# A change to a kernel

A Trainium2 kernel in Tile for eight cores. Each change is traced through the code before it is run; then its result is given, and at the end why.

## The inputs

From the reference program:

~~~python
D_MODEL = 1024
BATCH = 1
SEQ = 512
DEPTH = 1
HEAD_DIM = 64
A_Q_HEADS = 6
A_KV_HEADS = 2
A_GROUPS = A_Q_HEADS // A_KV_HEADS
B_Q_HEADS = 6
B_KV_HEADS = 2
B_GROUPS = B_Q_HEADS // B_KV_HEADS
M_HEADS = 4
N_MEM = 256
GRID_W = 64
Q_BLOCK = 128
WINDOW = 128
ROPE_THETA = 10000.0
N_BRANCHES = 3
N_EXPERTS = 32
TOP_K = 4
D_EXPERT = D_MODEL
SWIGLU_ALPHA = 1.702
SWIGLU_LIMIT = 7.0
MOE_BLOCK = 128
EPS = 1e-6
A_Q = A_Q_HEADS * HEAD_DIM
A_KV = A_KV_HEADS * HEAD_DIM
B_Q = B_Q_HEADS * HEAD_DIM
B_KV = B_KV_HEADS * HEAD_DIM
M_Q = M_HEADS * HEAD_DIM
GATE_W = N_BRANCHES * D_MODEL
IN_WIDTH = A_Q + 2 * A_KV + B_Q + 2 * B_KV + M_Q + GATE_W
kernel_name = "hybrid_gated_gqa_window_memory_moe_encoder"
_drawn_inputs = setup_float32
def setup_float32(seed: int = 0) -> dict:
    key = jax.random.key(0)
    ks = jax.random.split(key, 24)
    f32 = jnp.float32
    w = lambda k, shape, fan_in: jax.random.normal(k, shape, f32) * fan_in ** -0.5
    gain = lambda k, shape: 1.0 + 0.02 * jax.random.normal(k, shape, f32)
    small = lambda k, shape, sc: sc * jax.random.normal(k, shape, f32)
    L = DEPTH
    return {
        "x": jax.random.normal(ks[0], (BATCH, SEQ, D_MODEL), f32),
        "mem": jax.random.normal(ks[1], (BATCH, N_MEM, D_MODEL), f32),
        "norm_mix": gain(ks[2], (L, D_MODEL)),
        "w_in": w(ks[3], (L, D_MODEL, IN_WIDTH), D_MODEL),
        "q_norm_a": gain(ks[4], (L, HEAD_DIM)),
        "k_norm_a": gain(ks[5], (L, HEAD_DIM)),
        "sink_b": small(ks[6], (L, B_Q_HEADS), 0.5),
        "norm_mem": gain(ks[7], (L, D_MODEL)),
        "w_mem_kv": w(ks[8], (L, D_MODEL, 2 * M_Q), D_MODEL),
        "w_branch_a": w(ks[9], (L, A_Q, D_MODEL), A_Q),
        "w_branch_b": w(ks[10], (L, B_Q, D_MODEL), B_Q),
        "w_branch_m": w(ks[11], (L, M_Q, D_MODEL), M_Q),
        "w_out": w(ks[12], (L, D_MODEL, D_MODEL), D_MODEL),
        "norm_ffn": gain(ks[13], (L, D_MODEL)),
        "w_router": w(ks[14], (L, D_MODEL, N_EXPERTS), D_MODEL),
        "b_router": small(ks[15], (L, N_EXPERTS), 0.01),
        "w_gate_up": w(ks[16], (L, N_EXPERTS, D_MODEL, 2 * D_EXPERT), D_MODEL),
        "b_gate_up": small(ks[17], (L, N_EXPERTS, 2 * D_EXPERT), 0.02),
        "w_down": w(ks[18], (L, N_EXPERTS, D_EXPERT, D_MODEL), D_EXPERT),
        "b_down": small(ks[19], (L, N_EXPERTS, D_MODEL), 0.02),
        "norm_final": gain(ks[20], (D_MODEL,)),
    }
def setup_float32(seed=0):
    import zlib
    import numpy as np
    out = dict(_drawn_inputs(seed))
    spreads = {}
    factors = {'norm_mix': 3.018,
     'q_norm_a': 6.422,
     'k_norm_a': 7.023,
     'sink_b': 61.576,
     'norm_mem': 5.471,
     'b_gate_up': 18.361,
     'b_down': 21.312,
     'norm_final': 8.678,
     'norm_ffn': 4.428,
     'b_router': 6.634}
    for name, (base, spread) in spreads.items():
        noise = np.random.default_rng([zlib.crc32(name.encode()), seed]).standard_normal(out[name].shape)
        drawn = base * np.exp(spread * noise) if base else spread * noise
        out[name] = __import__('jax').numpy.asarray(drawn.astype(out[name].dtype))
    for name, factor in factors.items():
        out[name] = (out[name] * factor).astype(out[name].dtype)
    return out
def setup_inputs():
    return {k: jnp.asarray(v).astype(jnp.bfloat16) for k, v in setup_float32(0).items()}
~~~

## The kernel

This version passes the check below. Parts that the changes do not touch are left out, as marked.

~~~python
import numpy as np
import ml_dtypes
import concourse.bass as bass
from concourse import mybir
BF = mybir.dt.bfloat16
H16 = mybir.dt.float16
F32 = mybir.dt.float32
AF = mybir.ActivationFunctionType
OP = mybir.AluOpType
AX = mybir.AxisListType
GROUPS = [list(range(8))]
EPS = 1e-6
C = 104
def input_shard_spec():
    c8 = ("core_a", "core_b", "hbm")
    return {
        "x": (None, c8, None),
        "w_gate_up": (None, c8, None, None),
        "b_gate_up": (None, c8, None),
        "w_down": (None, c8, None, None),
        "b_down": (None, c8, None),
    }
def _tables():
    s = np.arange(512)
    rows, cols = s // 64, s % 64
    def tab(pos, d):
        inv = np.float32(10000.0) ** (-np.arange(0, d, 2, dtype=np.float32) / np.float32(d))
        ang = pos.astype(np.float32)[:, None] * inv[None, :].astype(np.float32)
        c, sn = np.cos(ang), np.sin(ang)
        return np.concatenate([c, c], 1), np.concatenate([-sn, sn], 1)
    ca1, sa1 = tab(rows, 32)
    ca2, sa2 = tab(cols, 32)
# ... lines 33 to 39 left out
    p = np.arange(128)
    ident = np.eye(128, dtype=np.float32)
    sel = np.zeros((128, 3, 6), np.float32)
    hi = p // 64
# ... lines 44 to 49 left out
    iota = np.tile(np.arange(128, dtype=np.float32), (128, 1))
    e2 = ((p[:, None] % 64) == (p[None, :] % 64)).astype(np.float32)
    h1 = np.concatenate([ident, e2], 1).astype(np.float16)
    h2 = np.concatenate([tri, iota, sel.reshape(128, 18)], 1).astype(np.float16)
    return rope, win, h1, h2
def kernel(tc, ins, outs):
    nc = tc.nc
# ... lines 57 to 65 left out
    def order(b, a, sync=False):
        cls = mybir.DependencyClass.Sync if sync else mybir.DependencyClass.NoSync
        raw = lambda v: v if isinstance(v, mybir.Instruction) else v.ins
        tc.add_manual_dep(raw(b), raw(a).name,
                          mybir.DependencyInfo(cls, mybir.DependencyReason.DATA), reason="order")
    def last_ins():
        return nc.cur_bb.bb.instructions[-1]
    bulk_log = []
    DEPTH = 4
    def bulk(out, in_, free=False):
        ins_ = nc.sync.dma_start(out=out, in_=in_)
        if not free and len(bulk_log) >= DEPTH:
            order(ins_, bulk_log[-DEPTH], sync=True)
        bulk_log.append(ins_)
        return ins_
    with tc.sbuf_pool(name="wp", bufs=10) as wp, tc.sbuf_pool(name="cst", bufs=1) as cp, \
            tc.psum_pool(name="ps", bufs=8) as pp:
        ta_cm = tc.sbuf_pool(name="ta", bufs=1)
        tp = ta_cm.__enter__()
        ap = tp
        def bank(shape, dt=F32):
            return pp.tile(shape, dt, name="bk", tag="bk")
        def wtile():
            return wp.tile([128, 4096], BF, name="w", tag="w")
        warm = cp.tile([128, 1], F32, name="warm")
        nc.vector.memset(warm[:], 0.0)
        x2 = cp.tile([128, 512], BF, name="x2")
        nc.sync.dma_start(out=x2[0:64, :], in_=x[:, 0:512])
        nc.scalar.dma_start(out=x2[64:128, :], in_=x[:, 512:1024])
        h1 = cp.tile([128, 256], H16, name="h1")
        nc.sync.dma_start(out=h1[:], in_=h1_d[:, :])
        ident, e2 = h1[:, 0:128], h1[:, 128:256]
        gmix = ap.tile([128, 512], BF, name="gmix")
        for h in range(2):
            nc.scalar.dma_start(out=gmix[h * 64:(h + 1) * 64, :],
                                in_=ins["norm_mix"][0][h * 512:(h + 1) * 512].unsqueeze(0).broadcast_to([64, 512]))
        wkv_t = wtile()
        wkv = wkv_t[:].rearrange("p (k c) -> p k c", k=8)
        for k4 in range(2):
# ... lines 105 to 108 left out
        rp = ap.tile([128, 128], F32, name="rp")
        nc.sync.dma_start(out=rp[:], in_=rope_d[bass.ds(pid_sp, 1)].rearrange("a p f -> (a p) f"))
        gq = ap.tile([128, 2, 64], BF, name="gq")
        nc.gpsimd.dma_start(out=gq[0:64, 0, :], in_=ins["q_norm_a"][0].unsqueeze(0).broadcast_to([64, 64]))
        nc.gpsimd.dma_start(out=gq[0:64, 1, :], in_=ins["k_norm_a"][0].unsqueeze(0).broadcast_to([64, 64]))
        h2c = cp.tile([128, 274], H16, name="h2c")
        nc.sync.dma_start(out=h2c[:], in_=h2_d[:, :])
        tri, iota, sel = h2c[:, 0:128], h2c[:, 128:256], h2c[:, 256:274]
        wq_t = [wtile() for _ in range(2)]
        wq = [t[:].rearrange("p (k c) -> p k c", k=4) for t in wq_t]
        for (t, a, b) in ((0, 0, 4), (1, 0, 2), (1, 2, 4)):
# ... lines 120 to 123 left out
        win = ap.tile([128, 512], BF, name="win")
# ... lines 125 to 127 left out
        grow = ap.tile([16, 128], BF, name="grow")
        nc.sync.dma_start(out=grow[0:8, :], in_=ins["norm_mem"][0].rearrange("(k p) -> k p", p=128))
        nc.sync.dma_start(out=grow[8:16, :], in_=ins["norm_ffn"][0].rearrange("(k p) -> k p", p=128))
        snk = ap.tile([128, 6], BF, name="snk")
        nc.sync.dma_start(out=snk[:], in_=ins["sink_b"][0].unsqueeze(0).broadcast_to([128, 6]))
        mem = ap.tile([128, 2, 1024], BF, name="mem", tag="m4", bufs=2)
        nc.sync.dma_start(out=mem[:], in_=ins["mem"][0].rearrange("(c p) d -> p c d", p=128))
        wms = ap.tile([128, 8, 64], BF, name="wms")
        nc.sync.dma_start(out=wms[:], in_=ins["w_mem_kv"][0][:, bass.ds(pid_sp * 64, 64)].rearrange("(k p) c -> p k c", p=128))
        wg_t = wtile()
        wg = wg_t[:, 0:3072].rearrange("p (k c) -> p k c", k=8)
        for j in range(2):
            bulk(wg[:, j * 4:j * 4 + 4, :], w_in[j * 512:(j + 1) * 512, bass.ds(pid_sp * 384 + 1536, 384)]
                 .rearrange("(k p) c -> p k c", p=128))
        wb = [wtile() for _ in range(2)]
        wb4 = [t[:].rearrange("p (i n) -> p i n", i=4) for t in wb]
        bulk(wb4[0][:, 3, :], ins["w_branch_m"][0][0:128, :])
# ... lines 145 to 150 left out
        wr = ap.tile([128, 8, 32], BF, name="wr")
        nc.sync.dma_start(out=wr[:], in_=ins["w_router"][0].rearrange("(k p) c -> p k c", p=128))
        wo = [wtile() for _ in range(2)]
        for j in range(4):
            bulk(wo[j // 2][:, (j % 2) * 2048:(j % 2 + 1) * 2048].rearrange("p (k c) -> p k c", k=2),
                 ins["w_out"][0][j * 256:(j + 1) * 256, :].rearrange("(k p) c -> p k c", p=128))
        gffn = cp.tile([128, 512], BF, name="gffn")
        gfin = cp.tile([128, 512], BF, name="gfin")
        for t, v in ((gffn, ins["norm_ffn"][0]), (gfin, ins["norm_final"])):
            for h in range(2):
                nc.sync.dma_start(out=t[h * 64:(h + 1) * 64, :],
                                  in_=v[h * 512:(h + 1) * 512].unsqueeze(0).broadcast_to([64, 512]))
        br = cp.tile([128, 32], BF, name="br")
        nc.sync.dma_start(out=br[:], in_=ins["b_router"][0].unsqueeze(0).broadcast_to([128, 32]))
        bgr = cp.tile([64, 128], BF, name="bgr")
        nc.sync.dma_start(out=bgr[:], in_=ins["b_gate_up"][0].rearrange("e (c f) -> (e c) f", f=128))
        ys = cp.tile([128, 4, 1024], H16, name="ys", tag="big8", bufs=4)
        nc.gpsimd.dma_start(out=ys[C:C + 1].rearrange("p e c -> p (e c)"),
                            in_=ins["b_down"][0].rearrange("(o e) c -> o (e c)", o=1))
        def load_gu(e, q):
            t = wtile()
            src = ins["w_gate_up"][0, e].rearrange("(k p) c -> p k c", p=128)
            for hh in range(4):
                bulk(t[:, hh * 1024:(hh + 1) * 1024].rearrange("p (k c) -> p k c", k=2),
                     src[:, hh * 2:(hh + 1) * 2, q * 512:(q + 1) * 512])
            return t[:].rearrange("p (k c) -> p k c", k=8)
        def load_dn(e, q):
            t = wtile()
            src = ins["w_down"][0, e].rearrange("(k p) c -> p k c", p=128)
            for hh in range(4):
                bulk(t[:, hh * 1024:(hh + 1) * 1024].rearrange("p (k c) -> p k c", k=1),
                     src[:, q * 4 + hh:q * 4 + hh + 1, :])
            return t[:].rearrange("p (k c) -> p k c", k=4)
        hT_all = cp.tile([128, 8, 512], H16, name="hT_all", tag="big8", bufs=4)
        h2a = cp.tile([128, 8, 512], H16, name="h2a", tag="big8", bufs=4)
        kv = ap.tile([128, 8, 256], H16, name="kv")
        gT = ap.tile([128, 8, 192], H16, name="gT")
        Ga = cp.tile([128, 8, 32], H16, name="Ga")
        kmv = ap.tile([128, 8, 128], H16, name="kmv")
        cc_cm = tc.collective(replica_groups=GROUPS, shared_outs=[kv[:], hT_all[:], gT[:], h2a[:], Ga[:], kmv[:]], sems=6)
        cc = cc_cm.__enter__()
        sent = []
        def exchange(i, dst, src, **how):
            cc.remote_dma_broadcast_einops(dst, src, remote_sem=cc.sems[i], **how)
            sent.append(last_ins())
            cc.wait_inc(cc.sems[i], 16, acquire=[dst])
        ET = mybir.EngineType
        ms_cm = tc.manual_schedule(engines={ET.PE, ET.Activation, ET.DVE, ET.Pool})
        ms_cm.__enter__()
        zz = cp.tile([128, 128], BF, name="zz")
# ... lines 201 to 203 left out
        def keep_warm(n, src):
            bw = bank([128, 4, 128])
            for _ in range(n):
                nc.tensor.matmul(bw[:], src[:, 0:128], src[:, 0:128].unsqueeze(1).broadcast_to([128, 4, 128]), start=True, stop=True)
        mhalf = cp.tile([128, 1], F32, name="mhalf")
        nc.vector.memset(mhalf[:], -0.5)
        expo = cp.tile([128, 1], F32, name="expo")
        nc.vector.memset(expo[0:64], -0.5)
        nc.vector.memset(expo[64:128], 0.0)
        m2 = cp.tile([128, 128], F32, name="m2")
        nc.vector.tensor_scalar(out=m2[:], in0=e2, scalar1=1.0 / 1024, scalar2=None, op0=OP.mult)
        identb = ap.tile([128, 128], BF, name="identb")
        nc.vector.tensor_copy(identb[:], ident)
        ones = cp.tile([128, 128], H16, name="ones")
        nc.gpsimd.memset(ones[:], 1.0)
        ident32 = cp.tile([128, 128], F32, name="ident32")
        nc.gpsimd.tensor_copy(ident32[:], ident)
        gsw = ap.tile([128, 2, 64], BF, name="gsw")
        nc.gpsimd.memset(gsw[64:128], 1.0)
        gv, gw = (t[0:64].rearrange("p s (a b c) -> p (s a) b c", a=2, b=2) for t in (gq, gsw))
        for b in range(2):
            nc.gpsimd.tensor_copy(gw[:, :, b, :], gv[:, :, 1 - b, :])
        ct = ap.tile([128, 2, 64], F32, name="ct")
        st = ap.tile([128, 2, 64], F32, name="st")
        def rstd_half(src, name, warm_n=0):
            junk = tp.tile([128, 512], BF, name="junk", tag="junk")
            ss = tp.tile([128, 1], F32, name="ss_" + name)
            nc.scalar.activation(junk[:], src, AF.Square, accum_out=ss[:])
            pm = bank([128, 1])
            nc.tensor.matmul(pm[:], m2[:], ss[:], start=True, stop=True)
            r = tp.tile([128, 1], F32, name="r_" + name)
            nc.vector.tensor_scalar(out=ss[:], in0=pm[:], scalar1=EPS, scalar2=None, op0=OP.add)
            nc.gpsimd.tensor_tensor(out=r[:], in0=ss[:], in1=mhalf[:], op=OP.pow)
            return r
        keep_warm(8, zz[:])
        r1 = rstd_half(x2[:], "x")
        keep_warm(5, zz[:])
        h16 = tp.tile([128, 512], H16, name="h16")
        nc.vector.scalar_tensor_tensor(out=h16[:], in0=x2[:], scalar=r1[:], in1=gmix[:], op0=OP.mult, op1=OP.mult)
        nc.gpsimd.tensor_tensor(out=ct[:], in0=rp[:, 0:64].unsqueeze(1).broadcast_to([128, 2, 64]), in1=gq[:], op=OP.mult)
        nc.gpsimd.tensor_tensor(out=st[:], in0=rp[:, 64:128].unsqueeze(1).broadcast_to([128, 2, 64]), in1=gsw[:], op=OP.mult)
        ph = bank([128, 4, 128], H16)
        for c in range(4):
            nc.tensor.transpose(ph[:, c, :], h16[:, c * 128:(c + 1) * 128], ident)
        hT = ap.tile([128, 8, 64], H16, name="hT")
        nc.vector.tensor_copy(hT[:].rearrange("p (h c) t -> p c h t", h=2), ph[:].rearrange("p c (h t) -> p c h t", h=2))
        def swapped(ap2, heads, a):
            return ap2.rearrange("p (h b c) -> p h b c", h=heads * a, b=2)
        def rope_parts(pz, pzs, nh, gi, name):
            def scratch(nm):
                if nh == 6:
                    return tp.tile([128, 512], F32, name=nm + name, tag="scr2", bufs=4)[:, 0:384].rearrange("p (h d) -> p h d", h=6)
                return tp.tile([128, nh, 64], F32, name=nm + name)[:]
            sq, t1, t2 = scratch("sq"), scratch("t1"), scratch("t2")
            bc = lambda t: t[:, gi, :].unsqueeze(1).broadcast_to([128, nh, 64])
            hd = lambda p: p.rearrange("p (h d) -> p h d", d=64)
            nc.scalar.activation(sq.rearrange("p h d -> p (h d)"), pz, AF.Square, scale=0.125)
            nc.vector.tensor_tensor(out=t2, in0=hd(pzs), in1=bc(st), op=OP.mult)
            return sq, t1, t2, lambda: nc.vector.tensor_tensor(out=t1, in0=hd(pz), in1=bc(ct), op=OP.mult)
        bkv = bank([128, 512])
        bks = bank([128, 128])
        for k in range(8):
            l = hT[:, k, :]
            for b in range(2):
                o = slice(b * 64, b * 64 + 64)
                nc.tensor.matmul(bkv[o, 0:256], l, wkv[:, k, b * 256:(b + 1) * 256], start=(k == 0), stop=(k == 7))
            for s in range(2):
                for b in range(2):
                    o = slice(b * 64, b * 64 + 64)
                    ov = swapped(bks[o, :], 2, 2 - b)
                    wv = swapped(wkv[:, k, b * 256:b * 256 + 128], 2, 2 - b)
                    nc.tensor.matmul(ov[:, :, s, :], l, wv[:, :, 1 - s, :], start=(k == 0 and s == 0),
                                     stop=(k == 7 and s == 1), skip_group_check=True)
        pay = ap.tile([128, 256], H16, name="pay")
        k16 = tp.tile([128, 2, 64], H16, name="k16")
        sqk, t1k, t2k, mul1k = rope_parts(bkv[:, 0:128], bks[:], 2, 1, "k")
        nc.scalar.copy(pay[:, 128:256], bkv[:, 128:256])
        ssk = tp.tile([128, 2], F32, name="ssk")
        nc.vector.tensor_reduce(out=ssk[:], in_=sqk, axis=AX.X, op=OP.add)
        nc.vector.tensor_scalar(out=ssk[:], in0=ssk[:], scalar1=EPS, scalar2=None, op0=OP.add)
        fack = tp.tile([128, 2], F32, name="fack")
        nc.gpsimd.tensor_tensor(out=fack[:], in0=ssk[:], in1=expo[:].broadcast_to([128, 2]), op=OP.pow)
        mul1k()
        nc.vector.tensor_tensor(out=t1k, in0=t1k, in1=t2k, op=OP.add)
        nc.vector.tensor_tensor(out=k16[:], in0=t1k, in1=fack[:].unsqueeze(2).broadcast_to([128, 2, 64]), op=OP.mult)
        bq = bank([128, 512])
        bqs = bank([128, 384])
# ... lines 291 to 310 left out
        g16 = tp.tile([16, 128], H16, name="g16")
        pgt_ = bank([128, 16], H16)
        gcol = tp.tile([128, 16], F32, name="gcol")
# ... lines 314 to 320 left out
        q16 = tp.tile([128, 6, 64], H16, name="q16")
# ... lines 322 to 325 left out
        qm16 = tp.tile([128, 128], H16, name="qm16")
        nc.scalar.copy(qm16[:], bq[:, 384:512])
        ssq = tp.tile([64, 6], F32, name="ssq")
        nc.vector.tensor_reduce(out=ssq[:], in_=sqq[0:64], axis=AX.X, op=OP.add)
        nc.vector.tensor_scalar(out=ssq[:], in0=ssq[:], scalar1=EPS, scalar2=None, op0=OP.add)
        fq = tp.tile([64, 6], F32, name="fq")
# ... lines 332 to 337 left out
        qT = tp.tile([128, 2, 192], H16, name="qT")
        nc.vector.tensor_copy(qT[:].rearrange("p b (i t) -> p i b t", i=3), pq[:, 0:3].rearrange("p i (b t) -> p i b t", b=2))
        qmT = tp.tile([128, 128], H16, name="qmT")
        nc.scalar.copy(qmT[:], pq[:, 3])
        memT = tp.tile([128, 8, 256], BF, name="memT", tag="m4", bufs=2)
        ms = tp.tile([128, 2], F32, name="ms")
# ... lines 344 to 356 left out
        fs6 = tp.tile([128, 3, 6], F32, name="fs6")
        nc.vector.scalar_tensor_tensor(out=fs6[:], in0=pf[:].unsqueeze(1).broadcast_to([128, 3, 6]), scalar=128.0,
                                       in1=sel.rearrange("p (a b) -> p a b", a=3), op0=OP.mult, op1=OP.mult)
        fs = tp.tile([128, 3], F32, name="fs")
# ... lines 361 to 364 left out
        wmg = tp.tile([128, 8, 64], H16, name="wmg")
        snk3 = cp.tile([128, 3], F32, name="snk3")
        tsel = tp.tile([128, 3, 6], F32, name="tsel")
# ... lines 368 to 393 left out
        def sm_a(key, ps_s, ncol, sink, fac=None):
            m = tp.tile([128, 1], F32, name="m", tag="m", bufs=6)
            nc.vector.tensor_reduce(out=m[:], in_=ps_s, axis=AX.X, op=OP.max)
            nb = tp.tile([128, 1], F32, name="nb", tag="nb", bufs=6)
            sm = tp.tile([128, 1], F32, name="sm", tag="sm", bufs=6)
            P = tp.tile([128, ncol], H16, name="P", tag="P%d" % ncol, bufs=3 if ncol == 512 else 2)
# ... lines 400 to 408 left out
            if sink is not None:
                es = tp.tile([128, 1], F32, name="es", tag="es", bufs=3)
                nc.scalar.activation(es[:], sink, AF.Exp, bias=nb[:])
            sc[key] = (P, sm, es)
        def sm_b(key, ncol):
            P, sm, es = sc[key]
            if es is not None:
                nc.vector.tensor_tensor(out=sm[:], in0=sm[:], in1=es[:], op=OP.add)
            rc = tp.tile([128, 1], F32, name="rc", tag="rc", bufs=4)
            nc.vector.reciprocal(rc[:], sm[:])
            Pn = tp.tile([128, ncol], H16, name="Pn", tag="Pn%d" % ncol, bufs=3 if ncol == 512 else 2)
            nc.vector.tensor_scalar(out=Pn[:], in0=P[:], scalar1=rc[:], scalar2=None, op0=OP.mult)
            sc[key] = Pn
        oT = tp.tile([128, 8, 64], H16, name="oT")
        PT = [tp.tile([128, 8, 128], H16, name="PT%d" % T, tag="scr2", bufs=4) for T in range(3)]
        def pt_tile(T):
            pt = bank([128, 8, 128], H16)
            for R in range(8):
                for bi in range(2):
                    nc.tensor.transpose(pt[bi * 64:(bi + 1) * 64, R, :], sc["P", T, bi][:, R * 64:(R + 1) * 64], ident)
            return pt
        def pt_copy(T, pt):
            nc.vector.tensor_copy(PT[T][:, 0:4, :], pt[:, 0:4, :])
            nc.scalar.copy(PT[T][:, 4:8, :], pt[:, 4:8, :])
        gs = ap.tile([128, 8, 192], H16, name="gs")
        def gates(i):
            pz = bank([128, 8, 64])
            for k in range(8):
                nc.tensor.matmul(pz[:], wg[:, k, i * 128:(i + 1) * 128], hT_all[:, :, k * 64:(k + 1) * 64],
                                 start=(k == 0), stop=(k == 7))
            return pz
        def gates_act(i, pz):
            nc.scalar.activation(gs[:, :, i * 64:(i + 1) * 64], pz[:], AF.Tanh, scale=0.5)
        def A_(T, bi):
            sm_a(("P", T, bi), sc[T, bi][:], 512, snk3[:, T:T + 1] if bi == 1 else None, fs[:, T:T + 1] if bi == 0 else None)
        def B_(T, bi):
            sm_b(("P", T, bi), 512)
# ... lines 446 to 449 left out
        mr = tp.tile([128, 2], F32, name="mr")
# ... lines 451 to 466 left out
        pay2 = ap.tile([128, 2, 64], H16, name="pay2")
# ... lines 468 to 486 left out
        kmT = tp.tile([128, 2, 256], H16, name="kmT")
# ... lines 488 to 508 left out
        def pv_one(T, osl, qsl, g):
            og = slice(g * 64, g * 64 + 64)
            for R in range(8):
                for bi in range(2):
                    kr = slice(bi * 64, bi * 64 + 64)
                    nc.tensor.matmul(po[bi][og, osl], kv[kr, R, 128 + g * 64:128 + (g + 1) * 64], PT[T][kr, R, qsl],
                                     start=(R == 0), stop=(R == 7))
        pv_one(0, slice(0, 128), slice(0, 128), 0)
        pv_one(1, slice(0, 128), slice(0, 128), 1)
        for g in range(2):
            pv_one(2, slice(128, 192), slice(g * 64, g * 64 + 64), g)
        ptm = bank([128, 4, 128], H16)
        for j in range(2):
            for c in range(2):
                nc.tensor.transpose(ptm[:, j * 2 + c, :], sc["P", "m", j][:, c * 128:(c + 1) * 128], ident)
        for bi in range(2):
            eng = (nc.vector.tensor_copy, nc.scalar.copy)[bi]
            eng(oT[:, 3 * bi:3 * bi + 3, :], po[bi][:].rearrange("p (i t) -> p i t", i=3))
        PTm = tp.tile([128, 4, 128], H16, name="PTm")
        nc.vector.tensor_copy(PTm[:], ptm[:])
        mT = tp.tile([128, 8, 64], H16, name="mT")
        mm_ = [tp.tile([128, 8, 64], H16, name="mm%d" % b) for b in range(3)]
        pbr = [bank([128, 8, 64]) for _ in range(3)]
        def branch(b, ks):
            for R in range(8):
                for i, k in enumerate(ks):
                    nc.tensor.matmul(pbr[b][:, R, :], wbr[k][:, R * 128:(R + 1) * 128], oT[:, k, :],
                                     start=(i == 0), stop=(i == len(ks) - 1))
        def gate_mul(b, Rs):
            nc.vector.scalar_tensor_tensor(out=mm_[b][:, Rs], in0=g24[:, b * 8 + Rs.start:b * 8 + Rs.stop, :], scalar=1.0,
                                           in1=pbr[b][:, Rs], op0=OP.add, op1=OP.mult)
        branch(0, (0, 1, 2))
        gate_mul(0, slice(0, 8))
        pom = bank([128, 2, 64])
        for j in range(2):
            for c in range(2):
                for hp in range(2):
                    r = slice(hp * 64, hp * 64 + 64)
                    nc.tensor.matmul(pom[r, j, :], kmv[:, 4 + 2 * j + hp, c * 64:(c + 1) * 64],
                                     PTm[:, j * 2 + c, hp * 64:(hp + 1) * 64], start=(c == 0), stop=(c == 1))
        nc.scalar.copy(oT[:, 6:8, :], pom[:])
        branch(1, (3, 4, 5))
        gate_mul(1, slice(0, 8))
        branch(2, (6, 7))
        nc.vector.tensor_tensor(out=mm_[0][:], in0=mm_[0][:], in1=mm_[1][:], op=OP.add)
        keep_warm(6, zz[:])
        pxo = bank([128, 512])
        for hh in range(2):
            Rs = slice(hh * 4, hh * 4 + 4)
            gate_mul(2, Rs)
            nc.vector.tensor_tensor(out=mT[:, Rs], in0=mm_[0][:, Rs], in1=mm_[2][:, Rs], op=OP.add)
            for R in range(hh * 4, hh * 4 + 4):
                for h in range(2):
                    nc.tensor.matmul(pxo[h * 64:(h + 1) * 64, :], mT[:, R, :],
                                     wo[R // 4][:, (R % 4) * 1024 + h * 512:(R % 4) * 1024 + (h + 1) * 512],
                                     start=(R == 0), stop=(R == 7))
        xn = cp.tile([128, 512], F32, name="xn")
        nc.vector.scalar_tensor_tensor(out=xn[:], in0=pxo[:], scalar=0.5, in1=x2[:], op0=OP.mult, op1=OP.add)
        wr32 = ap.tile([128, 8, 32], F32, name="wr32")
        nc.gpsimd.tensor_tensor(out=wr32[:], in0=wr[:], in1=gcol[:, 8:16].unsqueeze(2).broadcast_to([128, 8, 32]), op=OP.mult)
        bgT = cp.tile([128, 64], F32, name="bgT")
        bgf = tp.tile([64, 128], H16, name="bgf")
        nc.gpsimd.tensor_copy(bgf[:], bgr[:])
        p2 = bank([128, 4, 128])
        for c in range(4):
            nc.tensor.transpose(p2[:, c, :], xn[:, c * 128:(c + 1) * 128], ident32[:])
        r2 = rstd_half(xn[:], "x2")
        xnT = tp.tile([128, 4, 128], F32, name="xnT", tag="scr2", bufs=4)
        nc.scalar.copy(xnT[:, 0:2], p2[:, 0:2])
        nc.vector.tensor_copy(xnT[:, 2:4], p2[:, 2:4])
        h2s = ap.tile([128, 512], H16, name="h2s")
# ... lines 580 to 585 left out
        lg = tp.tile([128, 32], F32, name="lg")
        nc.vector.scalar_tensor_tensor(out=lg[:], in0=pl[:], scalar=r2[:], in1=br[:], op0=OP.mult, op1=OP.add)
        v8 = tp.tile([128, 8], F32, name="v8")
        nc.vector.max(out=v8[:], in_=lg[:])
        nv = tp.tile([128, 1], F32, name="nv")
        nc.vector.tensor_scalar(out=nv[:], in0=v8[:, 0:1], scalar1=-1.0, scalar2=None, op0=OP.mult)
        ex = tp.tile([128, 32], F32, name="ex")
        nc.scalar.activation(ex[:], lg[:], AF.Exp, bias=nv[:])
        gsum = tp.tile([128, 1], F32, name="gsum")
        eg = tp.tile([128, 32], F32, name="eg")
        nc.vector.scalar_tensor_tensor(out=eg[:], in0=lg[:], scalar=v8[:, 3:4], in1=ex[:], op0=OP.is_ge, op1=OP.mult,
                                       accum_out=gsum[:])
        rg = tp.tile([128, 1], F32, name="rg")
        nc.vector.reciprocal(rg[:], gsum[:])
        G = ap.tile([128, 32], H16, name="G")
# ... lines 601 to 604 left out
        psb = bank([128, 64], H16)
        nc.tensor.transpose(psb[:], bgf[:], ident[0:64, 0:64])
        nc.scalar.copy(bgT[:], psb[:])
        keep_warm(14, h2s[:])
        ms_cm.__exit__(None, None, None)
        ta_cm.__exit__(None, None, None)
        tm_cm = tc.sbuf_pool(name="tm", bufs=1, reuse_waits="tile")
        tp = tm_cm.__enter__()
        Gl = cp.tile([128, 8, 4], H16, name="Gl")
        nc.vector.tensor_copy(Gl[:], Ga[:, :, bass.ds(pid_dve * 4, 4)])
        mk = cp.tile([128, 8, 4], H16, name="mk")
        nc.vector.tensor_scalar(out=mk[:], in0=Gl[:], scalar1=0.0, scalar2=None, op0=OP.is_gt)
        pp_ = bank([128, 8, 4])
        nc.tensor.matmul(pp_[:], tri[0:64, :], mk[0:64], start=True, stop=False, skip_group_check=True)
        for R in range(7):
            nc.tensor.matmul(pp_[:, R + 1:8, :], ones[0:64, :], mk[0:64, R:R + 1, :].broadcast_to([64, 7 - R, 4]),
                             start=False, stop=(R == 6), skip_group_check=True)
        pen = tp.tile([128, 8, 4], F32, name="pen")
        nc.vector.tensor_scalar(out=pen[:], in0=mk[:], scalar1=-4096.0, scalar2=4096.0, op0=OP.mult, op1=OP.add)
        pos = cp.tile([128, 8, 4], F32, name="pos")
        nc.vector.tensor_tensor(out=pos[:], in0=pp_[:], in1=pen[:], op=OP.add)
        ST = cp.tile([128, 4, 512], H16, name="ST")
        Ss, Sgs = [None] * 4, [None] * 4
        def select(e):
            S = tp.tile([128, 8, C], H16, name="S", tag="S", bufs=2)
            for hh in range(2 if e == 0 else 1):
                Rs = slice(hh * 4, hh * 4 + 4) if e == 0 else slice(0, 8)
                n = Rs.stop - Rs.start
                nc.vector.tensor_tensor(out=S[:, Rs], in0=iota[:, 0:C].unsqueeze(1).broadcast_to([128, n, C]),
                                        in1=pos[:, Rs, e:e + 1].broadcast_to([128, n, C]), op=OP.is_equal)
            Sg = tp.tile([64, 8, C + 2], H16, name="Sg", tag="Sg", bufs=2)
            nc.gpsimd.tensor_tensor(out=Sg[:, :, 0:C], in0=S[0:64], in1=Gl[0:64, :, e:e + 1].broadcast_to([64, 8, C]), op=OP.mult)
            nc.gpsimd.tensor_copy(Sg[:, :, C:C + 1], Gl[0:64, :, e:e + 1])
            Ss[e], Sgs[e] = S, Sg
        def gather(e):
            S = Ss[e]
            pg = [bank([128, 4, C]) for _ in range(2)]
            for c in range(4):
                for R in range(8):
                    for h in range(2):
                        r = slice(h * 64, h * 64 + 64)
                        nc.tensor.matmul(pg[h][:, c, :], h2a[r, R, c * 128:(c + 1) * 128], S[r, R, :],
                                         start=(R == 0), stop=(R == 7))
            xs = tp.tile([128, 8, C], H16, name="xs", tag="xs", bufs=2)
            nc.vector.tensor_copy(xs[:, 0:4], pg[0][:])
            nc.scalar.copy(xs[:, 4:8], pg[1][:])
            return xs
        def slot_side(e):
            pst = bank([128, 8, 64], H16)
            for R in range(8):
                nc.tensor.transpose(pst[0:C + 1, R, :], Sgs[e][:, R, 0:C + 1], ident[0:64, 0:64])
            nc.scalar.copy(ST[0:C + 1, e, :], pst[0:C + 1].rearrange("p r t -> p (r t)"))
        def gate_up(e, xs):
            act = tp.tile([128, 8, C], H16, name="act", tag="act", bufs=2)
            for hf in range(2):
                wgq = load_gu(e, hf)
                wlq = load_gu(e, 2 + hf)
                pgt = bank([128, 4, C])
                plt = bank([128, 4, C])
                for wt, pt in ((wgq, pgt), (wlq, plt)):
                    for f in range(4):
                        for k in range(8):
                            nc.tensor.matmul(pt[:, f, :], wt[:, k, f * 128:(f + 1) * 128], xs[:, k, :],
                                             start=(k == 0), stop=(k == 7))
                gt = tp.tile([128, 4, C], H16, name="gt", tag="gt", bufs=2)
                lt = tp.tile([128, 4, C], H16, name="lt", tag="lt", bufs=2)
                th = tp.tile([128, 4, C], H16, name="th", tag="th", bufs=2)
                for f in range(4):
                    bg = bgT[:, e * 16 + hf * 4 + f:e * 16 + hf * 4 + f + 1]
                    nc.vector.tensor_scalar(out=gt[:, f], in0=pgt[:, f], scalar1=bg, scalar2=7.0, op0=OP.add, op1=OP.min)
                nc.scalar.activation(th[:], gt[:], AF.Tanh, scale=0.851)
                for f in range(4):
                    bl = bgT[:, e * 16 + 8 + hf * 4 + f:e * 16 + 8 + hf * 4 + f + 1]
                    nc.vector.tensor_scalar(out=lt[:, f], in0=plt[:, f], scalar1=bl, scalar2=7.0, op0=OP.add, op1=OP.min)
                nc.vector.tensor_scalar(out=lt[:], in0=lt[:], scalar1=-7.0, scalar2=1.0, op0=OP.max, op1=OP.add)
                nc.vector.tensor_tensor(out=lt[:], in0=lt[:], in1=gt[:], op=OP.mult)
                nc.vector.scalar_tensor_tensor(out=act[:, hf * 4:hf * 4 + 4].rearrange("p a b -> p (a b)"),
                                               in0=th[:].rearrange("p a b -> p (a b)"), scalar=1.0,
                                               in1=lt[:].rearrange("p a b -> p (a b)"), op0=OP.add, op1=OP.mult)
            return act
        def down(e, act):
            wdq = [load_dn(e, 0), load_dn(e, 1)]
            pd = [bank([128, 512]) for _ in range(2)]
            for f in range(8):
                for h in range(2):
                    nc.tensor.matmul(pd[h][0:C], act[:, f, :], wdq[f // 4][:, f % 4, h * 512:(h + 1) * 512],
                                     start=(f == 0), stop=(f == 7))
            for h in range(2):
                nc.scalar.activation(ys[0:C, e, h * 512:(h + 1) * 512], pd[h][0:C], AF.Copy, scale=0.5)
        yp = None
        def partial_combine():
            for R in range(8):
                pc = bank([128, 512])
                for j in range(3):
                    for h in range(2):
                        nc.tensor.matmul(pc[h * 64:(h + 1) * 64, :], ST[0:C + 1, j, R * 64:(R + 1) * 64],
                                         ys[0:C + 1, j, h * 512:(h + 1) * 512], start=(j == 0), stop=(j == 2))
                dst, srcv = yp[:, :, R, :], pc[:].rearrange("p (a f) -> p a f", a=2)
                if R % 2 == 0:
                    nc.vector.tensor_copy(dst, srcv)
                else:
                    nc.scalar.copy(dst, srcv)
        select(0)
        xs = gather(0)
        for e in range(3):
            act = gate_up(e, xs)
            slot_side(e)
            select(e + 1)
            xs = gather(e + 1)
            down(e, act)
        yp = cp.tile([128, 2, 8, 256], H16, name="yp", tag="big8", bufs=4)
        slot_side(3)
        partial_combine()
        act = gate_up(3, xs)
        yr = [cp.tile([128, 8, 256], H16, name="yr%d" % a) for a in range(2)]
        fa = [cp.tile([128, 8, 256], BF, name="fa%d" % a) for a in range(2)]
        with tc.collective(replica_groups=GROUPS, shared_outs=[t[:] for t in yr + fa], sems=4) as cc:
            x3 = tp.tile([128, 512], F32, name="x3")
            ss3 = tp.tile([128, 2], F32, name="ss3")
            for a in range(2):
                wd = wtile()
                wd4 = wd[:].rearrange("p (k h f) -> p k h f", k=8, h=2)
                srcd = ins["w_down"][0, 3].rearrange("(k p) c -> p k c", p=128)
                for kk in range(2):
                    for h in range(2):
                        bulk(wd4[:, kk * 4:kk * 4 + 4, h],
                             srcd[:, kk * 4:kk * 4 + 4, h * 512 + a * 256:h * 512 + (a + 1) * 256])
                pd = bank([128, 2, 256])
                for f in range(8):
                    nc.tensor.matmul(pd[0:C], act[:, f, :], wd4[:, f], start=(f == 0), stop=(f == 7))
                ysv = ys[0:C, 3].rearrange("p (h a f) -> p a h f", h=2, a=2)[:, a]
                nc.scalar.activation(ysv[:, 0], pd[0:C, 0], AF.Copy, scale=0.5)
                nc.vector.tensor_scalar(out=ysv[:, 1], in0=pd[0:C, 1], scalar1=0.5, scalar2=None, op0=OP.mult)
                for R in range(0, 8, 2):
                    pc = bank([128, 2, 256])
                    for i in range(2):
                        for h in range(2):
                            nc.tensor.matmul(pc[h * 64:(h + 1) * 64, i, :], ST[0:C + 1, 3, (R + i) * 64:(R + i + 1) * 64],
                                             ys[0:C + 1, 3, h * 512 + a * 256:h * 512 + (a + 1) * 256],
                                             start=(i == 0), stop=False, skip_group_check=True)
                    if R % 4 == 0:
                        nc.vector.tensor_tensor(out=yp[:, a, R:R + 2, :], in0=pc[:], in1=yp[:, a, R:R + 2, :], op=OP.add)
                    else:
                        nc.tensor.matmul(pc[:].rearrange("p a b -> p (a b)"), ident,
                                         yp[:, a, R:R + 2, :].rearrange("p a b -> p (a b)"), start=False, stop=True,
                                         skip_group_check=True)
                        nc.scalar.copy(yp[:, a, R:R + 2, :], pc[:])
                cc.remote_dma_broadcast_einops(yr[a][:], yp[:, a], remote_sem=cc.sems[a], rearrange="R p S f -> S p R f")
                cc.wait_inc(cc.sems[a], 16, acquire=[yr[a][:]])
            for a in range(2):
                psum = bank([128, 256])
                for R in range(8):
                    nc.tensor.matmul(psum[:], ident, yr[a][:, R, :], start=(R == 0), stop=(R == 7))
                asl = slice(a * 256, (a + 1) * 256)
                nc.vector.tensor_tensor(out=x3[:, asl], in0=psum[:], in1=xn[:, asl], op=OP.add)
                junk = tp.tile([128, 256], BF, name="junk3", tag="junk3", bufs=2)
                nc.scalar.activation(junk[:], x3[:, asl], AF.Square, accum_out=ss3[:, a:a + 1])
# ... lines 762 to 764 left out
            r3 = tp.tile([128, 1], F32, name="r3")
            nc.vector.tensor_scalar(out=r3[:], in0=pm[:], scalar1=EPS, scalar2=None, op0=OP.add)
            nc.gpsimd.tensor_tensor(out=r3[:], in0=r3[:], in1=mhalf[:], op=OP.pow)
            fo = tp.tile([128, 512], BF, name="fo")
            ov = outs[0][0].rearrange("(r t) (h c) -> h t r c", t=64, h=2)
            for a in range(2):
                asl = slice(a * 256, (a + 1) * 256)
                nc.vector.scalar_tensor_tensor(out=fo[:, asl], in0=x3[:, asl], scalar=r3[:], in1=gfin[:, asl],
                                               op0=OP.mult, op1=OP.mult)
                cc.remote_dma_broadcast_einops(fa[a][:], fo[:, asl], remote_sem=cc.sems[2 + a], repeat="R p f -> S p R f")
                cc.wait_inc(cc.sems[2 + a], 16, acquire=[fa[a][:]])
                for h in range(2):
                    eng = nc.sync if h == 0 else nc.scalar
                    eng.dma_start(out=ov[h][:, :, asl], in_=fa[a][h * 64:(h + 1) * 64])
        tm_cm.__exit__(None, None, None)
~~~

## The check

Each version is built for the chip and then run in the instruction-level simulator with its race detector on. The run must end, and the outputs must be finite and agree with the reference within bounds. A version can fail by a data race, a semaphore race, a deadlock, NaN or inf, wrong values, a read of memory that it has not written, or a refusal by the build. The simulator fills memory that was never written with NaN and refuses most reads of bytes that still belong to an earlier tile. Tile gives a tile its slot at its first write; tiles of one tag take their slots in the order in which the code first writes them, while other ready work may be reordered; a deadlock over slots is found when the kernel is built.

## Change 1, to the kernel above

~~~diff
--- before.py
+++ after.py
@@ -10,7 +10,7 @@
 AX = mybir.AxisListType
 GROUPS = [list(range(8))]
 EPS = 1e-6
-C = 104
+C = 64
 def input_shard_spec():
     c8 = ("core_a", "core_b", "hbm")
     return {
@@ -167,15 +167,15 @@
         ys = cp.tile([128, 4, 1024], H16, name="ys", tag="big8", bufs=4)
         nc.gpsimd.dma_start(out=ys[C:C + 1].rearrange("p e c -> p (e c)"),
                             in_=ins["b_down"][0].rearrange("(o e) c -> o (e c)", o=1))
-        def load_gu(e, q):
-            t = wtile()
+        def load_gu(e, q, tile=wtile):
+            t = tile()
             src = ins["w_gate_up"][0, e].rearrange("(k p) c -> p k c", p=128)
             for hh in range(4):
                 bulk(t[:, hh * 1024:(hh + 1) * 1024].rearrange("p (k c) -> p k c", k=2),
                      src[:, hh * 2:(hh + 1) * 2, q * 512:(q + 1) * 512])
             return t[:].rearrange("p (k c) -> p k c", k=8)
-        def load_dn(e, q):
-            t = wtile()
+        def load_dn(e, q, tile=wtile):
+            t = tile()
             src = ins["w_down"][0, e].rearrange("(k p) c -> p k c", p=128)
             for hh in range(4):
                 bulk(t[:, hh * 1024:(hh + 1) * 1024].rearrange("p (k c) -> p k c", k=1),
@@ -623,21 +623,37 @@
         nc.vector.tensor_scalar(out=pen[:], in0=mk[:], scalar1=-4096.0, scalar2=4096.0, op0=OP.mult, op1=OP.add)
         pos = cp.tile([128, 8, 4], F32, name="pos")
         nc.vector.tensor_tensor(out=pos[:], in0=pp_[:], in1=pen[:], op=OP.add)
+        pcnt = bank([128, 8, 4])
+        nc.tensor.matmul(pcnt[0:1], ones[0:64, 0:1], mk[0:64], start=True, stop=True)
+        cnt = tp.tile([1, 4], F32, name="cnt")
+        nc.vector.tensor_reduce(out=cnt[:], in_=pcnt[0:1].rearrange("p r e -> p e r"), axis=AX.X, op=OP.add)
+        nr = tp.tile([1, 5], F32, name="nr")
+        nc.vector.tensor_scalar(out=nr[:, 0:4], in0=cnt[:], scalar1=float(C), scalar2=None, op0=OP.is_gt)
+        for j in range(2, 512 // C + 1):
+            nc.vector.scalar_tensor_tensor(out=nr[:, 0:4], in0=cnt[:], scalar=float(j * C), in1=nr[:, 0:4], op0=OP.is_gt, op1=OP.add)
+        nc.vector.tensor_reduce(out=nr[:, 4:5], in_=nr[:, 0:4], axis=AX.X, op=OP.max)
+        nri = cp.tile([1, 5], mybir.dt.int32, name="nri")
+        nc.vector.tensor_copy(nri[:], nr[:])
+        ENG = [ET.PE, ET.Activation, ET.DVE, ET.Pool, ET.SP]
+        n_more = nc.values_load(nri[0:1, 4:5], engines=ENG, min_val=0, max_val=512 // C)
         ST = cp.tile([128, 4, 512], H16, name="ST")
         Ss, Sgs = [None] * 4, [None] * 4
-        def select(e):
+        def select_slots(e, posv, parts):
             S = tp.tile([128, 8, C], H16, name="S", tag="S", bufs=2)
-            for hh in range(2 if e == 0 else 1):
-                Rs = slice(hh * 4, hh * 4 + 4) if e == 0 else slice(0, 8)
-                n = Rs.stop - Rs.start
+            n = 8 // parts
+            for hh in range(parts):
+                Rs = slice(hh * n, hh * n + n)
                 nc.vector.tensor_tensor(out=S[:, Rs], in0=iota[:, 0:C].unsqueeze(1).broadcast_to([128, n, C]),
-                                        in1=pos[:, Rs, e:e + 1].broadcast_to([128, n, C]), op=OP.is_equal)
+                                        in1=posv[:, Rs].broadcast_to([128, n, C]), op=OP.is_equal)
             Sg = tp.tile([64, 8, C + 2], H16, name="Sg", tag="Sg", bufs=2)
             nc.gpsimd.tensor_tensor(out=Sg[:, :, 0:C], in0=S[0:64], in1=Gl[0:64, :, e:e + 1].broadcast_to([64, 8, C]), op=OP.mult)
-            nc.gpsimd.tensor_copy(Sg[:, :, C:C + 1], Gl[0:64, :, e:e + 1])
-            Ss[e], Sgs[e] = S, Sg
+            return S, Sg
+        def select(e):
+            Ss[e], Sgs[e] = select_slots(e, pos[:, :, e:e + 1], 2 if e == 0 else 1)
+            nc.gpsimd.tensor_copy(Sgs[e][:, :, C:C + 1], Gl[0:64, :, e:e + 1])
         def gather(e):
-            S = Ss[e]
+            return gather_slots(Ss[e])
+        def gather_slots(S, tag="xs"):
             pg = [bank([128, 4, C]) for _ in range(2)]
             for c in range(4):
                 for R in range(8):
@@ -645,7 +661,7 @@
                         r = slice(h * 64, h * 64 + 64)
                         nc.tensor.matmul(pg[h][:, c, :], h2a[r, R, c * 128:(c + 1) * 128], S[r, R, :],
                                          start=(R == 0), stop=(R == 7))
-            xs = tp.tile([128, 8, C], H16, name="xs", tag="xs", bufs=2)
+            xs = tp.tile([128, 8, C], H16, name="xs", tag=tag, bufs=2 if tag == "xs" else 1)
             nc.vector.tensor_copy(xs[:, 0:4], pg[0][:])
             nc.scalar.copy(xs[:, 4:8], pg[1][:])
             return xs
@@ -654,11 +670,11 @@
             for R in range(8):
                 nc.tensor.transpose(pst[0:C + 1, R, :], Sgs[e][:, R, 0:C + 1], ident[0:64, 0:64])
             nc.scalar.copy(ST[0:C + 1, e, :], pst[0:C + 1].rearrange("p r t -> p (r t)"))
-        def gate_up(e, xs):
+        def gate_up(e, xs, tile=wtile):
             act = tp.tile([128, 8, C], H16, name="act", tag="act", bufs=2)
             for hf in range(2):
-                wgq = load_gu(e, hf)
-                wlq = load_gu(e, 2 + hf)
+                wgq = load_gu(e, hf, tile)
+                wlq = load_gu(e, 2 + hf, tile)
                 pgt = bank([128, 4, C])
                 plt = bank([128, 4, C])
                 for wt, pt in ((wgq, pgt), (wlq, plt)):
@@ -683,14 +699,16 @@
                                                in1=lt[:].rearrange("p a b -> p (a b)"), op0=OP.add, op1=OP.mult)
             return act
         def down(e, act):
-            wdq = [load_dn(e, 0), load_dn(e, 1)]
+            down_slots(e, act, ys[0:C, e])
+        def down_slots(e, act, dst, tile=wtile):
+            wdq = [load_dn(e, 0, tile), load_dn(e, 1, tile)]
             pd = [bank([128, 512]) for _ in range(2)]
             for f in range(8):
                 for h in range(2):
                     nc.tensor.matmul(pd[h][0:C], act[:, f, :], wdq[f // 4][:, f % 4, h * 512:(h + 1) * 512],
                                      start=(f == 0), stop=(f == 7))
             for h in range(2):
-                nc.scalar.activation(ys[0:C, e, h * 512:(h + 1) * 512], pd[h][0:C], AF.Copy, scale=0.5)
+                nc.scalar.activation(dst[:, h * 512:(h + 1) * 512], pd[h][0:C], AF.Copy, scale=0.5)
         yp = None
         def partial_combine():
             for R in range(8):
@@ -715,6 +733,32 @@
         yp = cp.tile([128, 2, 8, 256], H16, name="yp", tag="big8", bufs=4)
         slot_side(3)
         partial_combine()
+        def spare():
+            return tp.tile([128, 4096], BF, name="w2", tag="w2", bufs=2)
+        with tc.If(n_more > 0):
+            for e in range(4):
+                pos2 = tp.tile([128, 8, 1], F32, name="pos2", tag="pos2")
+                nc.vector.tensor_copy(pos2[:], pos[:, :, e:e + 1])
+                rounds = nc.values_load(nri[0:1, e:e + 1], engines=ENG, min_val=0, max_val=512 // C)
+                with tc.For_i(0, rounds, 1):
+                    nc.vector.tensor_scalar(out=pos2[:], in0=pos2[:], scalar1=-float(C), scalar2=None, op0=OP.add)
+                    S, Sg = select_slots(e, pos2[:], 1)
+                    xs2 = gather_slots(S, "xs2")
+                    act2 = gate_up(e, xs2, spare)
+                    pst = bank([128, 8, 64], H16)
+                    for R in range(8):
+                        nc.tensor.transpose(pst[0:C, R, :], Sg[:, R, 0:C], ident[0:64, 0:64])
+                    ST2 = tp.tile([128, 512], H16, name="ST2", tag="ST2")
+                    nc.scalar.copy(ST2[0:C], pst[0:C].rearrange("p r t -> p (r t)"))
+                    ys2 = tp.tile([128, 1024], H16, name="ys2", tag="ys2")
+                    down_slots(e, act2, ys2[0:C], spare)
+                    for R in range(8):
+                        pc = bank([128, 512])
+                        for h in range(2):
+                            nc.tensor.matmul(pc[h * 64:(h + 1) * 64, :], ST2[0:C, R * 64:(R + 1) * 64],
+                                             ys2[0:C, h * 512:(h + 1) * 512], start=True, stop=True)
+                        dst = yp[:, :, R, :]
+                        nc.vector.tensor_tensor(out=dst, in0=pc[:].rearrange("p (a f) -> p a f", a=2), in1=dst, op=OP.add)
         act = gate_up(3, xs)
         yr = [cp.tile([128, 8, 256], H16, name="yr%d" % a) for a in range(2)]
         fa = [cp.tile([128, 8, 256], BF, name="fa%d" % a) for a in range(2)]
~~~

### Trace

1. The hunks, in order.
 - `C = 104` becomes `C = 64`: S, Sg, xs, act, gt, lt and th shrink, as do the partition ranges of `ys`, `ST`, `pd` and `pst`.
 - `load_gu` and `load_dn` take `tile=wtile`.
 - New `pcnt` (one bank), `cnt`, `nr`, `nri` and a `values_load` on five engines.
 - `select` splits into `select_slots` plus one copy; `gather` calls `gather_slots`, which takes a tag.
 - `gate_up` passes `tile`; `down` calls `down_slots` with a destination.
 - New `spare` (tag `w2`, 2 slots) and an `If` with four runtime loops, adding into `yp`, with tags `pos2`, `xs2`, `ST2` and `ys2`.

2. Does the bias row survive the new C? The DMA writes `ys[C:C+1]`, partition 64. `down_slots` writes `ys[0:C, e]`, partitions 0 to 63. `partial_combine` reads `ys[0:C + 1, j, ...]`, partitions 0 to 64, all written for j = 0, 1, 2. `ST[0:C + 1, e, :]` is written over 65 partitions by `slot_side`, whose transpose reads `Sgs[e][:, R, 0:C + 1]`. Columns 0 to 63 come from `select_slots`, column 64 from the copy that `select` now makes. Column 65 is unwritten and unread.

3. Do the matmul shapes hold? `pd[h][0:C]` has M = 64 from `act[:, f, :]`. `pg` is 4·64 fp32 = 1024 bytes, within one bank. In `gate_up`, `pt[:, f, :]` is 64 columns. For expert 3, `pd` is 512 fp32 columns, one bank, read over `0:C`. All fit.

4. Is the count right? `ones[0:64, 0:1]` against `mk[0:64]` gives `pcnt[0:1]`, [1, 8, 4]: tokens per (R, e). The reduction over R through `"p r e -> p e r"` yields `cnt` [1, 4]. One PSUM input goes to VectorE, which is legal, and the innermost axis is R. `mk` was written by VectorE and already feeds `pp_`.

5. Is the round number right? `nr` starts as cnt > 64; j runs from 2 to 8, adding cnt > 128, ..., cnt > 512. cnt = 60 gives 0, 64 gives 0, 65 gives 1, 128 gives 1, 129 gives 2. Slots 0 to 63 belong to the first pass, so 65 tokens need exactly one more. Column 4 is the maximum of columns 0 to 3, written before the five-column copy to int32. Every byte of `nri` is written before the loads, and the values are at most 7, below the declared 8.

6. Do overflow tokens get their slot? In the first trip `pos2 = pos - 64`: a token at 64 becomes 0 and matches iota 0; one at 103 becomes 39; one at 10 becomes -54 and matches nothing. Unselected tokens hold at least 4096 and lose at most 512, far above 63. A second trip subtracts from the same `pos2`, so 128 becomes 0. `pos2` is filled from `pos` before each loop, so the carried value starts fresh per expert.

7. Is a token or bias counted twice? `S` in a trip covers a disjoint range of positions. The loop uses `Sg[:, R, 0:C]` and `ST2[0:C]`, without the bias column, and `ys2[0:C]`, without the bias row. Column C of the first pass carries the gate for every token of the expert, so bias is added once, overflow tokens included.

8. Does `yp` exist when the loop adds? `partial_combine` writes all eight R over all partitions and both halves before the `If` in program order. The loop reads and writes `yp[:, :, R, :]` with `pc` split as "a f", the same column layout as `srcv`. For expert 3 the loop runs before its first-pass result; the later tail adds into `yp` again, so order does not matter numerically.

9. Are `pc` and `pst` completely written where read? `pc` receives h = 0 on partitions 0 to 63 and h = 1 on 64 to 127, each with `start=True, stop=True`; the groups lie in different quadrants. `pst[0:C]` receives eight transposes of [64, 64] and is read over 0:64.

10. Can slots deadlock inside the loop? `w2` has two slots: the first `gate_up` half takes wgq and wlq, its matmuls finish, the second half takes two, then `down_slots` two. Each pair's readers are written before the next pair, so releases precede demands. `xs` of expert 3 lives across the `If` in tag `xs`; the loop uses `xs2`, so it is not blocked. `act` has two slots, and expert 2's act is finished in `down(2)`. Ss and Sgs of expert 3 are consumed by gather and `slot_side` before. Eight banks meet at most four live tiles at a time.

11. Does space fit? `w2` adds 16 KiB, `ys2` 2 KiB, `xs2` and `ST2` 1 KiB each, while C tiles shrink. wp holds 80 KiB, cp about 60 KiB with `big8`, yr, fa and ST, and the tm pool about 34 KiB. About 175 KiB stands well below the roughly 208 KiB that the Trainium skill (SBUF) gives as usable.

12. Does a zero count hurt? `rounds` may be 0 for some experts while `n_more > 0`. A skipped body adds nothing; even an extra trip would find no match and add zeros. Cores may differ in rounds, but the block has no remote operation; the second collective is entered after it.

13. Do the bulk edges cross control flow? `order(ins_, bulk_log[-DEPTH], sync=True)` makes the first four bulks of a loop depend on bulks before it, and the first bulks of `gate_up(3, xs)` depend on bulks inside the last loop, inside the `If`. On a core with `n_more` = 0 those never run; a bare semaphore wait on them would hang. An ordinary data edge also leaves the block (`yp` written in the loop, read after), and that kind must be resolved at the block boundary; the loop's back edge drains and resets semaphores. Whether a manual edge is resolved likewise the Trainium skill does not say. The printed lines show no fault, only this exposure.

14. Is the removed code missed? The old `select` wrote column C before storing `Ss[e]`; the new one writes it before any `slot_side(e)`. `ET` is defined before `ENG`. `tile=wtile` binds after `wtile` exists.

15. Weighing: arithmetic, coverage, shapes, slots and space all close. The riskiest new access is the in-place add into `yp` from the loop, closed by `partial_combine()` writing all eight R before the block. The residual risk is the manual sync edge out of a conditional loop, which would show as a hang or a refusal. The forecast is a pass, with moderate confidence.

Verdict before the run: it passes the check (chance of passing: 58 in 100).

### Result

The version passed the check.

## Why change 1 passed

A near version deadlocked:

~~~text
concourse.bass_interp.DeadlockException: Deadlock detected!
Tile xs_2183 (needed by I-2083, BassTileConditionalBlock from kernel.py::736) is waiting for a slot of tag 'xs' (without tag= or offset=, a tile's tag is its name) of pool 'tm' (bufs=2); only 1 of that tag's slots is held (by xs_1975), but this control-flow block can't start until as many are free as its body uses.
If the tiles on a line above must be live at the same time, raise bufs= for their tag or give some of them another tag.
Core 0, ins I-3522, InstDMACopy from kernel.py::76 deadlocked waiting for instruction I-3464, InstDMACopy from kernel.py::76 to complete in instruction I-3522
[cut]
~~~

From that version to this one (the hunks that bear on the fault; 6 others are left out):

~~~diff
--- before.py
+++ after.py
@@ -654,5 +654,5 @@
         def gather(e):
             return gather_slots(Ss[e])
-        def gather_slots(S):
+        def gather_slots(S, tag="xs"):
             pg = [bank([128, 4, C]) for _ in range(2)]
             for c in range(4):
@@ -734,4 +734,6 @@
         slot_side(3)
         partial_combine()
+        def spare():
+            return tp.tile([128, 4096], BF, name="w2", tag="w2", bufs=2)
         with tc.If(n_more > 0):
             for e in range(4):
@@ -742,6 +744,6 @@
                     nc.vector.tensor_scalar(out=pos2[:], in0=pos2[:], scalar1=-float(C), scalar2=None, op0=OP.add)
                     S, Sg = select_slots(e, pos2[:], 1)
-                    xs2 = gather_slots(S)
-                    act2 = gate_up(e, xs2)
+                    xs2 = gather_slots(S, "xs2")
+                    act2 = gate_up(e, xs2, spare)
                     pst = bank([128, 8, 64], H16)
                     for R in range(8):
~~~

The place most likely to break was slot supply for the new conditional block. The message states the rule: a control-flow block "can't start until as many are free as its body uses". So no tag used in the body may have a slot held across the block, by a tile that the body does not use, if the body needs that slot.

One holder does cross it. `xs = gather(e + 1)` for expert 3 is written before `with tc.If(n_more > 0):` and read after it by `act = gate_up(3, xs)`. In the near version the body called `gather_slots(S)`, tag `xs`. The message shows that tag with bufs=2, one slot held by xs_1975, and the block waiting. Here the weight loads of its reader, `gate_up(3, xs)`, depend on bulks inside the block (step 13), so the holder's release can only come after the block, and the wait never ends.

`xs2 = gather_slots(S, "xs2")` with `bufs=2 if tag == "xs" else 1` removes that demand. `act` keeps its tag, but no act is live there: `down(2)` has used its last one, and expert 3's is made after the block.

The same edit moves weights from tag `w` to `w2` through `spare`. The printed message does not blame `w`. Body loads there would likely compete with weight loads of later code, such as those of `gate_up(3, xs)`, for slots; that effect alone is not run.

The trace in hindsight. Step 10 decided it: expert 3's `xs` "lives across the `If`" and "the loop uses `xs2`, so it is not blocked". It lacked the message's rule that the block reserves all its slots before starting, and argued from releases inside the body instead.

Step 10's "Eight banks meet at most four live tiles at a time" is unsupported: each loop trip writes two `pg`, two `pgt`, two `plt`, `pst`, two `pd` and eight `pc` in that tag, and ready work may overlap, so the code sets no bound of four.

Step 11 is an estimate, since the lines left out may hold further tiles; the build accepted the total. Step 13's doubt about manual edges out of the block is settled by the pass only for the build and for the paths that these inputs took in the simulator; whether any core had `n_more` = 0 is not printed, and nothing was run on a chip.

To carry over. When a change puts pool tiles inside a Tile conditional or loop, check for each tag the body uses whether a tile written before the block and read after it holds a slot the body needs.
